# A change to a kernel

A Trainium2 kernel in raw Bass. Each change is traced through the code before it is run; then its result is given, and at the end why.

## The inputs

From the reference program:

~~~python
D_MODEL = 1024
BATCH = 1
SEQ = 512
DEPTH = 1
N_META = 16
CHUNK = 128
PAD = CHUNK - N_META
RET_HEADS = 4
RET_DK = D_MODEL // RET_HEADS
RET_DV = 2 * RET_DK
SB_HEADS = D_MODEL // 64
SB_DH = 64
D_FF = -(-8 * D_MODEL // (3 * 256)) * 256
ROPE_BASE = 10000.0
NORM_EPS = 1e-6
GN_EPS = 1e-5
PROJ_SPLIT = (
    RET_HEADS * RET_DK,
    RET_HEADS * RET_DK,
    RET_HEADS * RET_DV,
    RET_HEADS * RET_DV,
    SB_HEADS * SB_DH,
    SB_HEADS * SB_DH,
    SB_HEADS * SB_DH,
    D_MODEL,
    D_MODEL,
)
PROJ_WIDTH = sum(PROJ_SPLIT)
HEAD_DIM = 64
MIX_WIDTH = D_MODEL
W_A = MIX_WIDTH // 2
W_B = MIX_WIDTH - W_A
N_HEADS_A = W_A // HEAD_DIM
N_HEADS_B = W_B // HEAD_DIM
CONV_A_WIDTH = 3
CONV_B_WIDTH = 31
IN_PROJ_WIDTH = 3 * W_A + 2 * W_B
D_FF_2 = ((8 * D_MODEL // 3 + 255) // 256) * 256
RMS_EPS = 1e-6
LN_EPS = 1e-5
_drawn_inputs = setup_inputs
def setup_inputs(seed=0):
    out = dict(first_inputs(seed))
    for name, value in second_inputs(seed + 1).items():
        if name != "x":
            out[name + "_2"] = value
    return out
def setup_inputs(seed=0):
    import zlib
    import numpy as np
    out = dict(_drawn_inputs(seed))
    spreads = {}
    factors = {'norm_mix_post': 2.669,
     'norm_ffn_pre': 2.716,
     'norm_ffn_post': 12.965,
     'conv_b_bias_2': 43.416,
     'ln_b_gain_2': 155.24,
     'ln_b_bias_2': 200.0,
     'pre_mix_norm_2': 4.566,
     'post_mix_norm_2': 15.38,
     'pre_ffn_norm_2': 3.675,
     'post_ffn_norm_2': 17.784,
     'meta_tokens_2': 2.678}
    for name, (base, spread) in spreads.items():
        noise = np.random.default_rng([zlib.crc32(name.encode()), seed]).standard_normal(out[name].shape)
        drawn = base * np.exp(spread * noise) if base else spread * noise
        out[name] = __import__('jax').numpy.asarray(drawn.astype(out[name].dtype))
    for name, factor in factors.items():
        out[name] = (out[name] * factor).astype(out[name].dtype)
    return out
~~~

## The kernel

This version passes the check below. Parts that the changes do not touch are left out, as marked.

~~~python
from contextlib import ExitStack
import numpy as np
import concourse.bass as bass
from concourse import mybir
F32 = mybir.dt.float32
F32R = mybir.dt.float32r
ACT = mybir.ActivationFunctionType
ALU = mybir.AluOpType
P = 128
D = 1024
DT = D // P
SEQ = 512
META = 16
FULL = META + SEQ
HALF = FULL // 2
X_PITCH = 576
MROWS = 4 * META
UNIT = 2048
RET_HEADS, RET_DK, RET_DV = 4, 256, 512
QUADS = 4
SB_DH = 64
D_FF = 2816
FF_PAIRS = D_FF // 256
WA = WB = 512
CT = WA // P
# ... lines 26 to 29 left out
KEY_LEN = [SEQ - P * b for b in range(BLOCKS)]
PACKED = sum(KEY_LEN)
KEY_BANK = [0, 1, 2, 2]
KEY_COL = [0, 0, 0, 256]
PARTS = [(0, 0, 512), (1, 512, 384), (2, 896, 384)]
BLOCKED = -(2.0 ** 100)
RQ_W = 4 * (SEQ + FULL + 2 * META)
STRIPS = {"P": 2, "R": 4, "D": 8}
# ... lines 38 to 49 stand in the diff
        ("w_out", "P" * 4),
        ("ffn0", "PP"),
        ("ffn", "PPDPPD" * 5),
        ("ffn_end", "D"),
        ("conv_b", "PPPP"),
# ... lines 55 to 69 left out
class Place:
    def __init__(self, phase, i=0, per_u=0, per_s=0, depth=2, first=0):
        assert per_u % 2 == 0 and per_s % depth == 0
        self.depth = depth
        self.first = first
        self.phase = phase
        self.u0, self.s0 = START[phase]
        self.i, self.per_u, self.per_s = i, per_u, per_s
    def unit(self, j):
        return self.u0 + j - self.per_u * self.first + self.per_u * self.i
    def ring(self, j):
        return (self.u0 + j) % 2
    def loads(self, j):
        return (self.u0 + j) // 2 + 1 - (self.per_u // 2) * self.first + (self.per_u // 2) * self.i
    def strip(self, j):
        return self.s0 + j - self.per_s * self.first + self.per_s * self.i
    def four(self):
        assert self.s0 % 4 == 0
        return Place(self.phase, self.i, self.per_u, self.per_s, 4, self.first)
    def bank(self, j):
        return (self.s0 + j) % self.depth * max(1, 4 // self.depth)
class Steps:
    def __init__(self, sem, names):
        self.sem, self.names, self.n = sem, list(names), 0
        self.index = {x: k for k, x in enumerate(self.names)}
        assert len(self.index) == len(self.names)
    def at(self, name, i=0):
# ... lines 97 to 102 left out
def build(nc, units, xfm, meta2, consts, dec, vecs, out):
    ctx = ExitStack()
    def sb(name, shape, dt=F32, where=ctx, align=32):
        return where.enter_context(nc.sbuf_tensor(name, shape, dt, align_bytes=align))
    def sem(name):
        return ctx.enter_context(nc.semaphore(name))
# ... lines 109 to 112 left out
    acc = sb("acc", [P, DT, SEQ])
# ... lines 114 to 117 left out
    vec = sb("vec", [P, VEC_COLS])
    psum = ctx.enter_context(nc.psum_tensor("psum", [P, 8, 512], F32))
    rot = sb("rot", [P, 2, FULL])
    mixer = ExitStack()
    quad_small = ExitStack()
    KM_hi = sb("KM_hi", [P, MROWS], F32R, quad_small)
    KM_lo = sb("KM_lo", [P, MROWS], F32R, quad_small)
    VM = sb("VM", [P, 2, P], F32, quad_small)
    VM_hi = sb("VM_hi", [P, 2, P], F32R, quad_small)
    VM_lo = sb("VM_lo", [P, 2, P], F32R, quad_small)
    quad_small.close()
    sig = sb("sig", [P, 2, FULL], where=mixer)
    quad = ExitStack()
    Q_hi = sb("Q_hi", [P, 2, SEQ], F32R, quad)
    Q_lo = sb("Q_lo", [P, 2, SEQ], F32R, quad)
    K_hi = sb("K_hi", [P, 2, 2, FULL], F32R, quad)
    K_lo = sb("K_lo", [P, 2, 2, FULL], F32R, quad)
    V_hi = sb("V_hi", [P, 2 * BLOCKS, 3, SB_DH], F32R, quad)
# ... lines 136 to 143 left out
    a_lo = sb("a_lo", [P, PACKED], F32R, quad)
    m_f = sb("m_f", [P, SEQ], F32, quad)
    m_hi = sb("m_hi", [P, SEQ], F32R, quad)
    m_lo = sb("m_lo", [P, SEQ], F32R, quad)
    Y = sb("Y", [P, SEQ], F32, quad)
# ... lines 149 to 155 stand in the diff
    qk = ExitStack()
    RQ_hi = sb("RQ_hi", [P, 2, SEQ], F32R, qk)
# ... lines 158 to 206 left out
    consts_in = sem("consts_in")
    rot_in = sem("rot_in")
# ... lines 209 to 213 left out
    strip_free = sem("strip_free")
# ... lines 215 to 254 left out
    r_pe = Steps(sem("r_pe"), ["scores", "y", "mean", "var"])
    premixed = sem("premixed")
# ... lines 257 to 262 stand in the diff
    f_dve = Steps(sem("f_dve"), ["act0", "act1", "prod", "M_lo"])
    eps_ready = sem("eps_ready")
# ... lines 265 to 274 left out
    c_pe = Steps(sem("c_pe"), [f"{x}{t}" for x in ("mean", "var") for t in range(CT)])
# ... lines 276 to 278 left out
        for phase in ("ffn0", "ffn0_2"):
# ... lines 280 to 286 left out
    def strip_view(bank, width):
        if width == FULL:
            return psum[:, bank:bank + 2, 0:HALF]
        return psum[:, bank, 0:SEQ]
# ... lines 291 to 299 left out
    def loop(eng, n, body, peel=0):
        for i in range(peel):
            body(i)
        if peel == n:
            return
        with eng.Fori(peel, n) as i:
            body(i)
    block = ctx.enter_context(nc.Block())
    @block.sync
    def _(sync):
        for n in range(4):
            sync.dma_start(h[:, 2 * n:2 * n + 2, :].rearrange("p a b -> p (a b)"),
                           xfm[:, 2 * FULL * n:2 * FULL * (n + 1)]).then_inc(x_in[n], 16)
# ... lines 313 to 324 stand in the diff
            sync.dma_start(w_raw[slot][:, :], units[bass.ds(u, 1), :, :].rearrange("a p c -> (a p) c"))\
# ... lines 326 to 330 left out
        def loads(first, last):
# ... lines 332 to 334 left out
            def body(i):
                for slot in range(2):
                    load(first + 2 * i + slot, (first + slot) % 2)
# ... lines 338 to 358 left out
    def _(pool):
# ... lines 360 to 372 left out
        nc.gpsimd.memset(acc[:, :, :], 0.0).then_inc(memset_done, 1)
# ... lines 374 to 377 left out
        for n in range(2):
            pool.wait_ge(post_done, (2 * n + 1) * DT)
            nc.gpsimd.memset(acc[:, :, :], 0.0).then_inc(acc_zero, 1)
    @block.tensor
    def _(pe):
        def mm3(dst, w2, x2, first, last, sig=None):
# ... lines 384 to 386 left out
            if sig:
                m.then_inc(*sig)
        def take(at, s, after_wide=None):
            if after_wide is not None and after_wide < 3:
                pe.wait_ge(strip_free, at.strip(s) - (1, 2, 2)[after_wide])
            elif not (type(at.strip(s)) is int and at.strip(s) < at.depth):
                pe.wait_ge(strip_free, at.strip(s) + 1 - at.depth)
        def unit(at, j, s, kind, width, x, cs=None, ready=None, after_wide=False):
            pe.wait_ge(w_lo_ready, at.unit(j) + 1)
            w = [ring3(r[at.ring(j)], kind) for r in (w_hi, w_lo)]
            tiles = {"P": 8, "R": 4, "D": 2}[kind]
            cs = range(STRIPS[kind]) if cs is None else cs
            groups = [cs[:2]] + [[c] for c in cs[2:]] if ready else [[c] for c in cs]
            halves = [(0, HALF), (HALF, FULL)] if width == FULL else [(META, FULL)]
            for group in groups:
                for c in group:
                    take(at, s + c, c if after_wide else None)
                for k in range(tiles):
                    if ready and group is groups[0]:
                        pe.wait_ge(*ready(k))
                    for c in group:
                        for n, (a, b) in enumerate(halves):
                            end = k == tiles - 1 and n == len(halves) - 1
                            mm3(psum[:, at.bank(s + c) + n, 0:b - a], [y[:, k, c * P:(c + 1) * P] for y in w],
                                x(k, a, b), k == 0, k == tiles - 1, (strip_done, 1) if end else None)
        def counted(sem, before):
            return lambda k: (sem, before + k + 1)
        def from_x(k, a, b):
# ... lines 415 to 435 left out
        def keep_warm(n, bank=5):
            for _ in range(n):
                nc.tensor.matmul(psum[:, bank, 0:P], ones[:, :], ones[:, :], start=True, stop=True)
# ... lines 439 to 445 left out
        def value_strip(at, j, s, half, meta):
            pe.wait_ge(w_lo_ready, at.unit(j) + 1)
# ... lines 448 to 457 left out
            if half == 0:
                rows = meta.stop - meta.start
# ... lines 460 to 465 left out
        def key_strip(at, j, s, ready=None, first=False):
            pe.wait_ge(w_lo_ready, at.unit(j) + 1)
# ... lines 468 to 479 left out
        def scores(t, r, at, s, g):
            pe.wait_ge(strip_free, at.strip(s) + 1)
            if not (type(g) is int and g == 0):
                pe.wait_ge(hd_act.sem, hd_act.at("a_part2", g - 1))
            for b in range(BLOCKS):
                dst = psum[:, 4 + KEY_BANK[b], KEY_COL[b]:KEY_COL[b] + KEY_LEN[b]]
# ... lines 486 to 529 left out
            mm3(psum[:, 3, :], split(VM_hi, VM_lo, ALL, t, ALL), (m_hi[:, :], m_lo[:, :]), False, True,
                mk_pe.step("y_meta"))
# ... lines 532 to 538 stand in the diff
            meta_logs(0, p, g)
            scores(0, 1, at, 1, g + 1)
            pe.wait_ge(v_dve.sem, v_dve.at("VM_lo", i))
            pe.wait_ge(strip_free, at.strip(1) + 1)
# ... lines 543 to 551 left out
            y = seq_of(Y_hi, Y_lo)
            if has_d:
# ... lines 554 to 574 stand in the diff
                scores(0, 0, at, ns + 1, g + 4)
            meta_outputs(1, p + 1)
            if has_next:
                meta_scores(0, p + 2)
        at = Place("quad_start")
# ... lines 580 to 585 left out
        quad_body(Place("quad_first"), 0, False, True)
        with pe.Fori(1, QUADS - 1) as i:
            quad_body(Place("quads", i, 4, 14, first=1), i, True, True)
        quad_body(Place("quad_last"), QUADS - 1, True, False)
# ... lines 590 to 600 stand in the diff
                for t in range(2):
                    mm3(psum[:, 4 + KEY_BANK[b], KEY_COL[b]:KEY_COL[b] + KEY_LEN[b]],
# ... lines 603 to 649 left out
        at = Place("head0")
# ... lines 651 to 657 left out
        def out_product(phase, x, n, ready=None):
# ... lines 659 to 664 left out
        def ffn(tag, n):
            def up_first(at, ready):
                for j in range(2):
                    pe.wait_ge(w_lo_ready, at.unit(j) + 1)
# ... lines 669 to 700 left out
        at = Place("conv_b")
        for j in range(4):
            unit(at, j, 2 * j, "P", FULL, from_x, None, counted(x_lo_ready, 2 * DT) if j == 0 else None)
        at = Place("conv_a")
# ... lines 705 to 707 left out
        at = Place("w_out2_a")
# ... lines 709 to 720 left out
        at = Place("w_out2_b").four()
# ... lines 722 to 729 left out
    def _(act):
        def a(out_, in_, f, **kw):
            return nc.scalar.activation(out_, in_, f, **kw)
        def split_hi(at, j):
            act.wait_ge(w_loaded[at.ring(j)], 16 * (at.loads(j) + 1))
            a(place_of(at.unit(j) + 2, at.ring(j))[0], w_raw[at.ring(j)][:, :], ACT.Copy).then_inc(w_hi_ready, 1)
        def strips(at, s, n=1):
            act.wait_ge(strip_done, at.strip(s) + n)
        def norm(n, src, width, k_split=None, first=None):
# ... lines 739 to 752 left out
            if width == FULL:
                dst, ps = wide(std[:, :]), psum[:, 6:8, 0:HALF]
            else:
                dst, ps = std[:, 0:SEQ], psum[:, 6, :]
# ... lines 757 to 759 left out
            a(dst, ps, ACT.Ln, scale=1.0 / D, bias=g_col(eps, 0)).then_inc(std_ready, 1)
            act.wait_ge(std_ready, 2 * n + 1)
            a(dst, dst, ACT.Exp, scale=-0.5).then_inc(std_ready, 1)
# ... lines 763 to 769 left out
        def squares(n, tile, width, ready, then=None):
            def src(k):
                ready(k)
                dst = sq[:, k % 2, 0:width]
                if k == 0 and n % 4:
                    dst = sq_sum if n % 2 else h_sq[:, :]
                a(dst, tile(k), ACT.Square).then_inc(sq_done, 1)
# ... lines 777 to 779 left out
        def use(functions):
# ... lines 781 to 787 stand in the diff
        def softplus(g):
# ... lines 789 to 809 left out
        def meta_softplus(p):
            act.wait_ge(mk_pe.sem, mk_pe.at("m_scores", p))
            a(m_f[0:MROWS, :], psum[0:MROWS, 7, :], ACT.Abs).then_inc(*mk_act.step("m_abs"))
            act.wait_ge(mk_act.sem, mk_act.at("m_abs", p))
            a(m_f[0:MROWS, :], m_f[0:MROWS, :], ACT.Exp, scale=-1.0).then_inc(*mk_act.step("m_exp"))
            act.wait_ge(mk_act.sem, mk_act.at("m_exp", p))
            a(m_f[0:MROWS, :], m_f[0:MROWS, :], ACT.Ln, bias=g_col("one", 0)[0:MROWS]).then_inc(*mk_act.step("m_ln"))
            act.wait_ge(mk_dve.sem, mk_dve.at("m_sp", p))
            a(m_hi[0:MROWS, :], m_f[0:MROWS, :], ACT.Copy).then_inc(*mk_act.step("m_hi"))
        def meta_weights(p):
            act.wait_ge(mk_pe.sem, mk_pe.at("m_rows", p))
            a(m_f[0:MROWS, :], psum[0:MROWS, 7, :], ACT.Exp).then_inc(*mk_act.step("am_exp"))
            act.wait_ge(mk_act.sem, mk_act.at("am_exp", p))
            a(m_hi[0:MROWS, :], m_f[0:MROWS, :], ACT.Copy).then_inc(*mk_act.step("am_hi"))
        def key_hi(t, at, s, p):
            strips(at, s)
            for r in range(2):
                own = slice(SB_DH * r, SB_DH * (r + 1))
                a(wide(K_hi[own, t, r, :]), strip_view(at.bank(s), FULL)[own], ACT.Copy)\
                    .then_inc(*qk_act.step(f"K_hi{r}"))
        def query_hi(t, at, s):
            strips(at, s)
            a(Q_hi[:, t, :], psum[:, at.bank(s), :], ACT.Copy, scale=SB_DH ** -0.5).then_inc(*qk_act.step("Q_hi"))
        def value_hi(at, half):
# ... lines 834 to 837 left out
            if half == 0:
                act.wait_ge(strip_free, at.strip(0) + 1)
                a(VM_hi[0:MROWS, :, :], VM[0:MROWS, :, :], ACT.Copy).then_inc(*v_act.step("VM_hi"))
        def y_hi(t, p):
            act.wait_ge(y_out, p + 1)
# ... lines 843 to 849 stand in the diff
                y_hi(1, p - 1)
# ... lines 851 to 853 left out
            split_hi(at, 0)
# ... lines 855 to 859 left out
            softplus(g + 2)
# ... lines 861 to 869 stand in the diff
                key_hi(0, at, ns, p + 2)
            weights(g + 3)
# ... lines 872 to 879 stand in the diff
          as_f32(X_lo[:, :, 0:META]).unsqueeze(2).broadcast_to([P, DT, 2, META]), ACT.Copy).then_inc(quad_ready, 1)
        a(XM[:, :, 2 * META:3 * META], as_f32(X_hi[:, :, 0:META]), ACT.Copy).then_inc(quad_ready, 1)
        act.wait_ge(ones_ready, 1)
        for x in (V_hi, V_lo):
            a(x[:, :, 1, :], ones[:, 0:SB_DH].unsqueeze(1).broadcast_to([P, 2 * BLOCKS, SB_DH]), ACT.Copy,
# ... lines 885 to 892 left out
        y_hi(1, 2 * QUADS - 1)
        at = Place("quad_end")
        strips(at, 7)
        split_hi(at, 0)
# ... lines 897 to 912 stand in the diff
                a(hi[:, t, :], turned[:, t, 0:width], ACT.Copy).then_inc(*t_act.step(f"R{x.upper()}_hi{t}"))
        def gate_hi(at, m):
            strips(at, 8 + m)
            a(gate[:, m, 0:SEQ], strip_view(at.bank(8 + m), SEQ), ACT.Sigmoid).then_inc(strip_free, 1)
        def head_body(at, i, has_next):
# ... lines 918 to 942 left out
            else:
                act.wait_ge(strip_free, at.strip(8))
# ... lines 945 to 979 left out
        at = Place("head0")
# ... lines 981 to 988 left out
        at = Place("head_out")
        for k in range(DT):
            act.wait_ge(mixed, k + 1)
            a(X_hi[:, k, META:FULL], acc[:, k, :], ACT.Copy).then_inc(m_split_hi, 1)
            if k % 4 == 3:
                split_hi(at, k // 4)
        def product_norm(phase, n):
# ... lines 996 to 1001 left out
            norm(n, squares(n, lambda k: acc[:, k, :], SEQ,
                            lambda k: act.wait_ge(strip_free, at.strip(k) + 1), next_weights), SEQ)
# ... lines 1004 to 1011 left out
        def ffn(tag, n):
            def gate_up(at, j, s, i, split=True):
                for c in range(2):
                    act.wait_ge(strip_free, at.strip(s + c) + 1)
                    a(silu_a[:, c, :], gate_in[:, c, :], ACT.Sigmoid).then_inc(*f_act.step(f"sig{c}"))
# ... lines 1017 to 1049 left out
        at = Place("conv_b")
        def take(at, s, n, f, dst, free=None):
            for c in range(2):
# ... lines 1053 to 1055 left out
                if n == FULL:
                    a(wide(dst[:, c, :]), strip_view(at.bank(s + c), FULL), f).then_inc(strip_free, 1)
                else:
                    a(dst[:, c, :], strip_view(at.bank(s + c), SEQ), f).then_inc(strip_free, 1)
        for half in range(2):
            take(at, 4 * half, FULL, ACT.Sigmoid, conv_sig, (c_dve.sem, c_dve.at("glu1")) if half else None)
# ... lines 1062 to 1064 left out
        at = Place("conv_a")
# ... lines 1066 to 1074 left out
        at = Place("w_out2_a")
        for j in range(2):
            for m in range(4 * j, 4 * j + 4):
                strips(at, m)
                a(acc[:, m, :], strip_view(at.bank(m), SEQ), ACT.Copy).then_inc(strip_free, 1)
# ... lines 1080 to 1086 left out
        act.wait_ge(c_pe.sem, c_pe.at(f"var{CT - 1}"))
# ... lines 1088 to 1091 left out
        def z_hi(t):
            act.wait_ge(c_dve.sem, c_dve.at(f"yb{t}"))
            a(y2_hi[:, CT + t, :], z[:, t, :], ACT.Copy).then_inc(*c_act.step(f"zhi{t}"))
# ... lines 1095 to 1104 left out
        at = Place("w_out2_b")
# ... lines 1106 to 1112 left out
        norm(5, squares(5, lambda k: acc[:, k, :], SEQ,
                        lambda k: act.wait_ge(strip_free, at.strip(k) + 1), next_weights), SEQ)
# ... lines 1115 to 1117 left out
    def _(dve):
        v = nc.vector
        def split_lo(at, j):
            dve.wait_ge(w_hi_ready, at.unit(j) + 3)
            hi, lo = place_of(at.unit(j) + 2, at.ring(j))
            v.tensor_tensor(lo, w_raw[at.ring(j)][:, :], as_f32(hi), ALU.subtract).then_inc(w_lo_ready, 1)
        def strips(at, s, n=1):
            dve.wait_ge(strip_done, at.strip(s) + n)
        def stt(out_, in0, scalar, in1, op0, op1):
            return v.scalar_tensor_tensor(out=out_, in0=in0, scalar=scalar, in1=in1, op0=op0, op1=op1)
        def norm_split(n, s, width, gain):
# ... lines 1129 to 1134 left out
            for k in range(DT):
                if k >= 2:
                    dve.wait_ge(x_lo_ready, DT * s + k - 1)
                stt(normed[:, k % 2, 0:width], h[:, k, cols], g_col(gain, k), std[:, 0:width],
                    ALU.mult, ALU.mult).then_inc(norm_scaled, 1)
# ... lines 1140 to 1142 left out
        def norm_add(n, p, gain, then=None):
            dve.wait_ge(std_ready, 2 * n + 2)
            for k in range(DT):
                stt(normed[:, k % 2, 0:SEQ], acc[:, k, :], g_col(gain, k), std[:, 0:SEQ],
                    ALU.mult, ALU.mult).then_inc(norm_scaled, 1)
# ... lines 1148 to 1158 left out
        def add_squares(n, k):
# ... lines 1160 to 1162 left out
            dst = sq_sum if n % 2 else h_sq[:, :]
            v.tensor_tensor(dst, dst, sq[:, k % 2, 0:SEQ], ALU.add).then_inc(sq_added, 1)
        def add_and_split(n, s, post, pre, at):
            def split(k):
                dve.wait_ge(x_hi_ready, DT * s + k + 1)
                stt(X_lo[:, k, META:FULL], h[:, k, META:FULL], g_col(pre, k), as_f32(X_hi[:, k, META:FULL]),
                    ALU.mult, ALU.subtract).then_inc(x_lo_ready, 1)
# ... lines 1170 to 1173 left out
            split_lo(at, 1)
        for u in range(2):
            first_split(u)
        dve.wait_ge(vec_in, 16)
# ... lines 1178 to 1184 stand in the diff
            for n in (1, 2, 0):
                bank, off, w = PARTS[n]
# ... lines 1187 to 1207 left out
        def meta_softplus(p):
            dve.wait_ge(mk_act.sem, mk_act.at("m_ln", p))
            stt(m_f[0:MROWS, :], psum[0:MROWS, 7, :], 0.0, m_f[0:MROWS, :], ALU.max, ALU.add).then_inc(*mk_dve.step("m_sp"))
            dve.wait_ge(mk_act.sem, mk_act.at("m_hi", p))
            v.tensor_tensor(m_lo[0:MROWS, :], m_f[0:MROWS, :], as_f32(m_hi[0:MROWS, :]), ALU.subtract).then_inc(*mk_dve.step("m_lo"))
        def meta_weights(p):
            dve.wait_ge(mk_act.sem, mk_act.at("am_hi", p))
            v.tensor_tensor(m_lo[0:MROWS, :], m_f[0:MROWS, :], as_f32(m_hi[0:MROWS, :]), ALU.subtract).then_inc(*mk_dve.step("am_lo"))
# ... lines 1216 to 1223 left out
        def key_lo(t, at, s, p):
            for r in range(2):
                own = slice(SB_DH * r, SB_DH * (r + 1))
# ... lines 1227 to 1232 left out
            dve.wait_ge(strip_free, at.strip(s) + 1)
# ... lines 1234 to 1236 left out
            v.tensor_copy(KM_lo[:, :].rearrange("p (h r m) -> p h r m", h=2, r=2),
                          as_f32(K_lo[:, t, :, 0:META]).unsqueeze(1).broadcast_to(twice)).then_inc(km_ready, 1)
# ... lines 1239 to 1242 left out
        def value_lo(at, half, i):
            dve.wait_ge(v_act.sem, v_act.at(f"V_hi{half}", i))
            blocks = (slice(None), slice(4 * half, 4 * half + 4), slice(0, 3, 2), slice(None))
            ins = v.tensor_tensor(V_lo[blocks],
                                  psum[:, at.bank(half), :].rearrange("p (a r c) -> p a r c", r=2, c=SB_DH),
                                  as_f32(V_hi[blocks]), ALU.subtract)
            if half:
                ins.then_inc(strip_free, 1)
# ... lines 1251 to 1258 stand in the diff
                .then_inc(*v_dve.step("VM_lo"))
        def add_up(dst, at, s, ms, norm=None):
            for n, m in enumerate(ms):
                strips(at, s + n)
                v.tensor_tensor(dst[:, m, :], dst[:, m, :], strip_view(at.bank(s + n), SEQ), ALU.add)\
                    .then_inc(strip_free, 1)
                if norm and m == 1 and norm % 4 == 3:
                    dve.wait_ge(sq_done, DT * norm + 1)
                    dve.wait_ge(eps_ready, norm // 4 + 1)
                    v.tensor_tensor(sq_sum, sq_sum, eps_v[:, :], ALU.add).then_inc(eps_added, 1)
                    dve.wait_ge(eps_added, norm // 4 + 1)
                if norm and m > 1:
# ... lines 1271 to 1277 stand in the diff
                y_lo(1, p - 1)
            value_lo(at, 0, i)
# ... lines 1280 to 1285 left out
            query_lo(1, at, 3, p + 1)
# ... lines 1287 to 1293 stand in the diff
            split_lo(at, 1)
# ... lines 1295 to 1312 stand in the diff
        key_lo(0, at, 0, 0)
        query_lo(0, at, 1, 0)
        split_lo(at, 0)
        quad_body(Place("quad_first"), 0, False, True)
# ... lines 1317 to 1319 left out
        quad_body(Place("quad_last"), QUADS - 1, True, False)
        y_lo(1, 2 * QUADS - 1)
        at = Place("quad_end")
# ... lines 1323 to 1335 stand in the diff
            strips(at, s)
            v.tensor_tensor(fold(turned[:, 0, 0:width]), strip_view(at.bank(s), width), cos, ALU.mult)\
                .then_inc(*t_dve.step(f"{x}_cos"))
            v.tensor_tensor(fold(turned[:, 1, 0:width]), strip_view(at.bank(s), width), sin, ALU.mult)\
                .then_inc(strip_free, 1)
        def second_tile(x, s, width, at, i, hi, lo):
            fold = wide if width == FULL else (lambda ap: ap)
            cos, sin = (fold(rot[:, n, FULL - width:]) for n in range(2))
# ... lines 1344 to 1347 left out
            v.tensor_tensor(fold(spare[1]), strip_view(at.bank(s), width), cos, ALU.mult).then_inc(strip_free, 1)
# ... lines 1349 to 1351 left out
            dve.wait_ge(strip_free, at.strip(s) + 1)
# ... lines 1353 to 1365 left out
        def head_body(at, i, has_next):
# ... lines 1367 to 1385 left out
            for b in range(BLOCKS):
                v.tensor_tensor(S_f[:, KEY_OFF[b]:KEY_OFF[b] + KEY_LEN[b]],
                                psum[:, 4 + KEY_BANK[b], KEY_COL[b]:KEY_COL[b] + KEY_LEN[b]],
                                decay[:, 0, 0:KEY_LEN[b]], ALU.mult).then_inc(*r_dve.step(f"S{b}"))
# ... lines 1390 to 1421 left out
            v.tensor_tensor(RY[:, :, :], RY[:, :, :], silu_g[:, :, :], ALU.mult).then_inc(*r_dve.step("yg"))
# ... lines 1423 to 1436 left out
            for e in range(4):
                v.tensor_tensor(RY[:, e, :], RY[:, e, :], r_std[:, :], ALU.mult).then_inc(*r_dve.step(f"z{e}"))
# ... lines 1439 to 1449 left out
            else:
                for n in range(3):
                    ms = range(3 * n, min(3 * n + 3, DT))
                    for m in ms:
                        dve.wait_ge(strip_free, at.strip(8 + m) + 1)
                        v.tensor_tensor(ret[:, m, :], ret[:, m, :], gate[:, m, 0:SEQ], ALU.mult)\
                            .then_inc(gate_used, 1)
                    for m in ms:
                        dve.wait_ge(gate_used, DT + m + 1)
                        v.tensor_tensor(acc[:, m, :], acc[:, m, :], ret[:, m, :], ALU.add).then_inc(premixed, 1)
                    split_lo(at, 5 + n)
        at = Place("head0")
# ... lines 1462 to 1470 left out
        gates("gate_b", lambda m, gate: v.tensor_tensor(acc[:, m, :], acc[:, m, :], gate, ALU.mult)
              .then_inc(gate_used, 1))
# ... lines 1473 to 1476 left out
        at = Place("head_out").four()
# ... lines 1478 to 1575 left out
        def gated_linear(half):
            at = Place("conv_b")
            dve.wait_ge(strip_free, at.strip(4 * half + 3) + 1)
# ... lines 1579 to 1581 left out
        def short_conv(half):
            at, o = Place("conv_a"), 6 * half
            dve.wait_ge(strip_free, at.strip(o + 3) + 1)
# ... lines 1585 to 1598 left out
        def y_a(half):
            at, o = Place("conv_a"), 6 * half
            dve.wait_ge(strip_free, at.strip(o + 5) + 1)
# ... lines 1602 to 1643 left out
        dve.wait_ge(c_pe.sem, c_pe.at(f"mean{CT - 1}"))
        for t in range(CT):
            stt(z[:, t, :], psum[:, 4, :], -1.0 / WB, z[:, t, :], ALU.mult, ALU.add).then_inc(*c_dve.step(f"zc{t}"))
# ... lines 1647 to 1649 left out
        for t in range(CT):
            v.tensor_tensor(z[:, t, :], z[:, t, :], std[:, 0:SEQ], ALU.mult).then_inc(*c_dve.step(f"zn{t}"))
# ... lines 1652 to 1662 left out
        at = Place("w_out2_b").four()
        for j in range(2):
            split_lo(at, j)
        dve.wait_ge(strip_free, at.strip(0))
# ... lines 1667 to 1672 left out
    ctx.close()
def z_done(t):
# ... lines 1675 to 1693 stand in the diff
    cos, sin = np.cos(ang), np.sin(ang)
    cm = np.zeros((P, N_CMAT, P), np.float32)
    cm[:, C_IDENT] = ident
    cm[:, C_BLOCKED] = np.where(i[:, None] < i[None, :], 0.0, BLOCKED)
    cm[:, C_TRI] = np.where(i[:, None] >= i[None, :], -1.0, 0.0)
    cm[:, C_ALL] = -1.0
    same = (i[:, None] < 2 * META) & (head[:, None] == head[None, :])
# ... lines 1701 to 1707 stand in the diff
    u = np.arange(SEQ)
    for n in range(RET_HEADS):
        diff = u[None, :] - i[:, None]
        dec[n, :, 0] = np.where(diff >= 0, np.exp(log_g[n] * np.maximum(diff, 0)), 0.0) * scale
        dec[n, :2 * META, 1] = np.exp(log_g[n] * (u[None, :] + META - i[:2 * META, None] % META)) * scale
    return consts, dec.reshape(RET_HEADS, P, 2 * SEQ).astype(np.float32)
def lay_out(inp):
    def P_unit(w, c):
        return w[:, c:c + 256].reshape(8, P, 256).transpose(1, 0, 2).reshape(P, UNIT)
    def R_unit(w, r, c):
        return w[r:r + 512, c:c + 512].reshape(4, P, 512).transpose(1, 0, 2).reshape(P, UNIT)
    def D_unit(w, r):
        return w[r:r + 256, :].reshape(2, P, 1024).transpose(1, 0, 2).reshape(P, UNIT)
    w_in, w_ret, w_sb, w_out = (inp[n][0] for n in ("w_in", "w_ret_out", "w_sb_out", "w_out"))
    w_fi, w_fo, w_in2, w_out2 = (inp[n][0] for n in ("w_ffn_in", "w_ffn_out", "w_in_2", "w_out_2"))
    w_g, w_u, w_d = (inp[n][0] for n in ("w_gate_2", "w_up_2", "w_down_2"))
    rq, rk, rv, rg, sq, sk, sv, ga, gb = np.cumsum([0, 1024, 1024, 2048, 2048, 1024, 1024, 1024, 1024])
    L = []
    def pair(t):
        return P_unit(np.concatenate([w_in[:, o + P * t:o + P * (t + 1)] for o in (sk, sq)], axis=1), 0)
# ... lines 1728 to 1740 stand in the diff
            L += [P_unit(w_in, o + 512 * n + c) for o in (rv, rg) for c in (0, 256)]
    L += [P_unit(w_out, 256 * k) for k in range(4)]
# ... lines 1743 to 1758 left out
    def tiles(a):
        n = a.shape[0]
        return a.T.reshape(-1, P, n).transpose(1, 0, 2).reshape(P, -1)
    xfm = tiles(np.concatenate([inp["meta_tokens"], inp["x"][0]], axis=0))
    meta2 = tiles(inp["meta_tokens_2"])
# ... lines 1764 to 1775 stand in the diff
    import concourse.bacc as _bacc
    from concourse.bass_utils import run_bass_kernel_spmd as _run
    laid = lay_out({k: np.asarray(x) for k, x in inputs.items()})
# ... lines 1779 to 1789 left out
~~~

## The check

Each version is built for the chip and then run in the instruction-level simulator with its race detector on. The run must end, and the outputs must be finite and agree with the reference within bounds. A version can fail by a data race, a semaphore race, a deadlock, NaN or inf, wrong values, a read of memory that it has not written, or a refusal by the build. The simulator fills memory that was never written with NaN and refuses most reads of bytes that still belong to an earlier tile.

## Change 1, to the kernel above

~~~diff
--- before.py
+++ after.py
@@ -38,12 +38,12 @@
 def plan():
     phases = [
         ("quad_start", "P"),
-        ("quad_first", "PPP"),
+        ("quad_first", "PPPP"),
         ("quads", "PPDP" * (QUADS - 2)),
-        ("quad_last", "PPD"),
+        ("quad_last", "PPDP"),
         ("quad_end", "D"),
         ("head0", "PP"),
-        ("gate_b", "P" * 4),
+        ("gate_b", "PP"),
         ("heads", "PPPPPPRR" * 3),
         ("head_last", "PPPPPPPP"),
         ("head_out", "RR"),
@@ -149,7 +149,7 @@
     Y_hi = sb("Y_hi", [P, 2, SEQ], F32R, quad)
     Y_lo = sb("Y_lo", [P, 2, SEQ], F32R, quad)
     cmat = sb("cmat", [P, N_CMAT, P], F32R, quad)
-    mask_v = sb("mask_v", [P, P], F32, quad)
+    logit = sb("logit", [P, 4, SEQ], F32, quad)
     quad.close()
     head = ExitStack()
     ret = sb("ret", [P, DT, SEQ], F32, head)
@@ -257,6 +257,7 @@
     mixed = sem("mixed")
     quad_ready = sem("quad_ready")
     gate_used = sem("gate_used")
+    logit_gate = sem("logit_gate")
     m_split_hi = sem("m_split_hi")
     m_split_lo = sem("m_split_lo")
     f_act = Steps(sem("f_act"), ["sig0", "sig1", "M_hi"])
@@ -313,12 +314,11 @@
             if n == 0:
                 sync.dma_start(vec[:, :], vecs).then_inc(vec_in, 16)
         def constant(dst, n):
-            sync.dma_start(dst, consts[:, CONST[n]:CONST[n + 1]]).then_inc(rot_in if n == 1 else consts_in, 16)
+            sync.dma_start(dst, consts[:, CONST[n]:CONST[n + 1]]).then_inc(rot_in if n == 0 else consts_in, 16)
         sync.dma_start(w_raw[0][:, :], units[0, :, :]).then_inc(w_loaded[0], 16)
-        constant(mask_v[:, :], 0)
-        constant(acc[:, 0:2, :].rearrange("p a b -> p (a b)")[:, 0:N_CMAT * P], 2)
+        constant(acc[:, 0:2, :].rearrange("p a b -> p (a b)")[:, 0:N_CMAT * P], 1)
         sync.dma_start(w_raw[1][:, :], units[1, :, :]).then_inc(w_loaded[1], 16)
-        constant(rot[:, :, :].rearrange("p a b -> p (a b)"), 1)
+        constant(rot[:, :, :].rearrange("p a b -> p (a b)"), 0)
         def load(u, slot):
             sync.wait_ge(w_hi_ready, u - 1)
             sync.wait_ge(w_lo_ready, u - 1)
@@ -532,7 +532,7 @@
         def quad_body(at, i, has_d, has_next):
             g, p = 4 * i, 2 * i
             dj, ds = 2, 4
-            nj, ns = (3, 12) if has_d else (2, 4)
+            nj, ns = 3, 12 if has_d else 6
             value_strip(at, 0, 0, 0, slice(0, MROWS))
             logs(g)
             value_strip(at, 0, 1, 1, None)
@@ -554,21 +554,21 @@
                 pe.wait_ge(y_lo_ready, p)
                 unit(at, dj, ds, "D", SEQ, y, range(4))
             else:
-                keep_warm(24, 2)
+                unit(at, dj, ds, "P", SEQ, from_x, [0])
             logs(g + 2)
             if has_d:
                 unit(at, dj, ds, "D", SEQ, y, range(4, 8))
+            else:
+                unit(at, dj, ds, "P", SEQ, from_x, [1])
             meta_logs(0, p + 1, g + 2)
             scores(1, 1, at, 3, g + 3)
             outputs(1, 0, g + 2, p + 1)
             if has_next:
                 key_strip(at, nj, ns)
             else:
-                pe.wait_ge(strip_free, at.strip(11) + 1)
-                keep_warm(20, 2)
+                unit(at, nj, ns, "P", SEQ, from_x, [0])
             logs(g + 3)
-            if has_next:
-                unit(at, nj, ns, "P", SEQ, from_x, [1])
+            unit(at, nj, ns, "P", SEQ, from_x, [1])
             meta_logs(1, p + 1, g + 3)
             outputs(1, 1, g + 3, p + 1)
             if has_next:
@@ -590,11 +590,9 @@
         pe.wait_ge(y_lo_ready, 2 * QUADS)
         unit(Place("quad_end"), 0, 0, "D", SEQ, seq_of(Y_hi, Y_lo))
         def gates(phase):
-            def body(i):
-                at = Place(phase, i, 2, 4)
-                for j in range(2):
-                    unit(at, j, 2 * j, "P", SEQ, from_x)
-            loop(pe, 2, body)
+            at = Place(phase)
+            for j in range(2):
+                unit(at, j, 2 * j, "P", SEQ, from_x)
         def ret_scores(i):
             pe.wait_ge(t_dve.sem, t_dve.at("k_meta", i))
             for b in range(BLOCKS):
@@ -781,7 +779,7 @@
             act.preload_act_table_set({"ln, exp": "natural_log_exp_and_others",
                                        "sigmoid": "sigmoid_and_others"}[functions])
         norm(0, squares(0, lambda k: h[:, k, :], FULL, lambda k: act.wait_ge(x_in[k // 2], 16)), FULL, 0)
-        act.wait_ge(consts_in, 16 * 2)
+        act.wait_ge(consts_in, 16)
         a(cmat[:, :, :].rearrange("p a b -> p (a b)"), acc[:, 0:2, :].rearrange("p a b -> p (a b)")[:, 0:N_CMAT * P],
           ACT.Copy).then_inc(cmat_ready, 1)
         H1, H0 = slice(SEQ, PACKED), slice(0, SEQ)
@@ -843,7 +841,7 @@
             a(Y_hi[:, t, :], Y[:, :], ACT.Copy).then_inc(y_hi_ready, 1)
         def quad_body(at, i, has_d, has_next):
             g, p = 4 * i, 2 * i
-            nj, ns = (3, 12) if has_d else (2, 4)
+            nj, ns = 3, 12 if has_d else 6
             softplus(g)
             meta_softplus(p)
             if has_d:
@@ -861,9 +859,8 @@
             split_hi(at, 1)
             meta_softplus(p + 1)
             weights(g + 2)
-            if has_d:
-                strips(at, 11)
-                split_hi(at, 2)
+            strips(at, ns - 1)
+            split_hi(at, 2)
             y_hi(0, p)
             softplus(g + 3)
             if has_next:
@@ -872,8 +869,8 @@
             if has_next:
                 query_hi(0, at, ns + 1)
             meta_weights(p + 1)
-            if has_next:
-                split_hi(at, nj)
+            strips(at, ns + 1)
+            split_hi(at, nj)
         at = Place("quad_start")
         act.wait_ge(x_lo_ready, DT)
         a(XM[:, :, 0:2 * META].rearrange("p k (r m) -> p k r m", r=2),
@@ -897,16 +894,17 @@
         def gates(phase):
             use("sigmoid")
             act.wait_ge(strip_free, START[phase][1])
-            def body(i):
-                at = Place(phase, i, 2, 4)
-                for j in range(2):
-                    for c in range(2):
-                        strips(at, 2 * j + c)
-                        if i or j:
-                            act.wait_ge(gate_used, 4 * i + 2 * j + c - 1)
-                        a(sig[:, c, 0:SEQ], strip_view(at.bank(2 * j + c), SEQ), ACT.Sigmoid).then_inc(strip_free, 1)
-                    split_hi(at, j)
-            loop(act, 2, body, 2)
+            at = Place(phase)
+            for m in range(DT):
+                if m >= 2:
+                    act.wait_ge(gate_used, m - 1)
+                if m < 4:
+                    a(sig[:, m % 2, 0:SEQ], logit[:, m, :], ACT.Sigmoid).then_inc(logit_gate, 1)
+                    continue
+                strips(at, m - 4)
+                a(sig[:, m % 2, 0:SEQ], strip_view(at.bank(m - 4), SEQ), ACT.Sigmoid).then_inc(strip_free, 1)
+                if m % 2:
+                    split_hi(at, m // 2 - 2)
         def turned_hi(x, hi, width, i):
             for t in range(2):
                 act.wait_ge(t_dve.sem, t_dve.at(f"{x}_r{t + 1}", i))
@@ -1178,7 +1176,7 @@
         for n in range(4):
             dve.wait_ge(x_in[n], 16)
         norm_split(0, 0, FULL, "pre_mix")
-        dve.wait_ge(consts_in, 16 * 2)
+        dve.wait_ge(consts_in, 16)
         def softplus(g, first=None, then=None):
             if first:
                 first()
@@ -1251,8 +1249,10 @@
                 return
             ins.then_inc(*v_dve.step("V_lo0"))
             own = slice(0, MROWS)
-            v.tensor_tensor(VM[own, :, :], psum[own, at.bank(0) + 1, 0:2 * P].rearrange("p (t c) -> p t c", t=2),
-                            mask_v[own, :].unsqueeze(1).broadcast_to([MROWS, 2, P]), ALU.mult)\
+            of_head = vec[own, VEC["head_rows"]:VEC["head_rows"] + 2]
+            v.tensor_tensor(VM[own, :, :].rearrange("p t (r c) -> p t r c", r=2),
+                            psum[own, at.bank(0) + 1, 0:2 * P].rearrange("p (t r c) -> p t r c", t=2, r=2),
+                            of_head.unsqueeze(1).unsqueeze(3).broadcast_to([MROWS, 2, 2, SB_DH]), ALU.mult)\
                 .then_inc(strip_free, 1)
             dve.wait_ge(v_act.sem, v_act.at("VM_hi", i))
             v.tensor_tensor(VM_lo[own, :, :], VM[own, :, :], as_f32(VM_hi[own, :, :]), ALU.subtract)\
@@ -1271,7 +1271,10 @@
                     add_squares(norm, m - 1)
         def quad_body(at, i, has_d, has_next):
             g, p = 4 * i, 2 * i
-            nj, ns = (3, 12) if has_d else (2, 4)
+            nj, ns = 3, 12 if has_d else 6
+            def take_logit(n, s):
+                strips(at, s)
+                v.tensor_copy(logit[:, n, :], strip_view(at.bank(s), SEQ)).then_inc(strip_free, 1)
             softplus(g)
             meta_softplus(p)
             if has_d:
@@ -1287,7 +1290,7 @@
             meta_weights(p)
             y_take(p)
             softplus(g + 2, has_d and (lambda: add_up(acc, at, 4, range(2))),
-                     has_d and (lambda: add_up(acc, at, 6, range(2, 4))))
+                     (lambda: add_up(acc, at, 6, range(2, 4))) if has_d else (lambda: take_logit(0, 4)))
             meta_softplus(p + 1)
             if has_d:
                 add_up(acc, at, 8, range(4, 6))
@@ -1295,18 +1298,23 @@
             weights(g + 2)
             if has_d:
                 add_up(acc, at, 10, range(6, 8))
-                split_lo(at, 2)
+            else:
+                take_logit(1, 5)
+            split_lo(at, 2)
             y_lo(0, p)
             softplus(g + 3)
             if has_next:
                 key_lo(0, at, ns, p + 2)
+            else:
+                take_logit(2, ns)
             weights(g + 3)
             if has_next:
                 query_lo(0, at, ns + 1, p + 2)
+            else:
+                take_logit(3, ns + 1)
             meta_weights(p + 1)
             y_take(p + 1)
-            if has_next:
-                split_lo(at, nj)
+            split_lo(at, nj)
         dve.wait_ge(quad_ready, 4)
         dve.wait_ge(keys_padded, 8)
         at = Place("quad_start")
@@ -1323,13 +1331,15 @@
         add_up(acc, at, 0, range(8))
         split_lo(at, 0)
         def gates(phase, use_gate):
-            for j in range(4):
-                at = Place(phase)
-                for c in range(2):
-                    m = 2 * j + c
-                    dve.wait_ge(strip_free, at.strip(m) + 1)
-                    use_gate(m, sig[:, c, 0:SEQ])
-                split_lo(at, j)
+            at = Place(phase)
+            for m in range(DT):
+                if m < 4:
+                    dve.wait_ge(logit_gate, m + 1)
+                else:
+                    dve.wait_ge(strip_free, at.strip(m - 4) + 1)
+                use_gate(m, sig[:, m % 2, 0:SEQ])
+                if m in (5, 7):
+                    split_lo(at, m // 2 - 2)
         def first_tile(x, s, width, at):
             fold = wide if width == FULL else (lambda ap: ap)
             cos, sin = (fold(rot[:, n, FULL - width:]) for n in range(2))
@@ -1675,19 +1685,18 @@
     return 2 * TAPS_B * (t // 2) + 2 * TAPS_B - 1 + t % 2
 C_IDENT, C_BLOCKED, C_TRI, C_ALL, C_TRI_META, C_ROWS = 0, 1, 2, 3, 4, 5
 N_CMAT = 7
-CONST = np.cumsum([0, P, 2 * FULL, N_CMAT * P]).tolist()
+CONST = np.cumsum([0, 2 * FULL, N_CMAT * P]).tolist()
 VEC, VEC_COLS = {}, 0
 for _name, _n in (("norm_eps", 1), ("no_eps", 1), ("eps_v", 1), ("gn_eps", 1), ("ln_eps", 1), ("one", 1), ("pre_mix", 8), ("post_mix", 8),
                   ("pre_ffn", 8), ("post_ffn", 8), ("pre_mix2", 8), ("post_mix2", 8), ("pre_ffn2", 8),
                   ("post_ffn2", 8), ("conv_a_w", CT * TAPS_A), ("conv_b_w", CT * TAPS_B), ("conv_b_bias", CT),
-                  ("ln_gain", CT), ("ln_bias", CT)):
+                  ("ln_gain", CT), ("ln_bias", CT), ("head_rows", 2)):
     VEC[_name] = VEC_COLS
     VEC_COLS += _n
 def constants():
     i = np.arange(P)
     ident = np.eye(P, dtype=np.float32)
     head = i % (2 * META) // META
-    mask_v = np.where((i[:, None] < MROWS) & (head[:, None] == i[None, :] // SB_DH), 1, 0).astype(np.float32)
     half = RET_DK // 2
     inv = np.float32(10000.0) ** (-np.arange(half, dtype=np.float32) / np.float32(half))
     ang = (np.arange(FULL, dtype=np.float32)[None, :] * inv[:, None]).astype(np.float32)
@@ -1701,7 +1710,7 @@
     cm[:, C_TRI_META] = np.where(same & (i[:, None] % META >= i[None, :] % META), -1.0, 0.0)
     for j in range(2):
         cm[:, C_ROWS + j] = np.where(head[None, :] == j, -1.0, 0.0)
-    consts = np.concatenate([mask_v, cos, sin, cm.reshape(P, -1)], axis=1).astype(np.float32)
+    consts = np.concatenate([cos, sin, cm.reshape(P, -1)], axis=1).astype(np.float32)
     log_g = np.log1p(-(2.0 ** (-5.0 - np.arange(RET_HEADS))))
     scale = RET_DK ** -0.5
     dec = np.zeros((RET_HEADS, P, 2, SEQ))
@@ -1728,13 +1737,13 @@
     L.append(pair(0))
     for q in range(QUADS):
         L += [P_unit(w_in, sv + 256 * q), pair(2 * q + 1)]
-        L += [D_unit(w_sb, 256 * (q - 1))] if q else []
-        L += [pair(2 * q + 2)] if q < QUADS - 1 else []
+        L += [D_unit(w_sb, 256 * (q - 1)) if q else P_unit(w_in, gb)]
+        L += [pair(2 * q + 2) if q < QUADS - 1 else P_unit(w_in, gb + 256)]
     L.append(D_unit(w_sb, 256 * (QUADS - 1)))
     for n in range(RET_HEADS + 1):
         L += [P_unit(w_in, o + 256 * n) for o in (rq, rk)] if n < RET_HEADS else []
         if n in (0, RET_HEADS):
-            L += [P_unit(w_in, (ga if n else gb) + 256 * k) for k in range(4)]
+            L += [P_unit(w_in, (ga if n else gb) + 256 * k) for k in range(0 if n else 2, 4)]
         if n:
             L += [R_unit(w_ret, 512 * (n - 1), c) for c in (0, 512)]
         if n < RET_HEADS:
@@ -1764,12 +1773,14 @@
     col = lambda a: a.reshape(-1, P).T
     const = lambda x: np.full((P, 1), x, np.float32)
     taps = lambda w: w.T.reshape(CT, P, -1).transpose(1, 0, 2).reshape(P, -1)
+    rows = np.arange(P)[:, None]
+    head_rows = np.where((rows < MROWS) & (rows % (2 * META) // META == np.arange(2)[None, :]), 1, 0).astype(np.float32)
     vecs = np.concatenate(
         [const(NORM_EPS), const(0.0), const(NORM_EPS * NORM_EPS * D / P), const(GN_EPS), const(LN_EPS), const(1.0)]
         + [col(inp[n][0]) for n in ("norm_mix_pre", "norm_mix_post", "norm_ffn_pre", "norm_ffn_post",
                                     "pre_mix_norm_2", "post_mix_norm_2", "pre_ffn_norm_2", "post_ffn_norm_2")]
         + [taps(inp["conv_a_w_2"][0]), taps(inp["conv_b_w_2"][0])]
-        + [col(inp[n][0]) for n in ("conv_b_bias_2", "ln_b_gain_2", "ln_b_bias_2")], axis=1)
+        + [col(inp[n][0]) for n in ("conv_b_bias_2", "ln_b_gain_2", "ln_b_bias_2")] + [head_rows], axis=1)
     consts, dec = constants()
     return dict(units=units, xfm=xfm, meta2=meta2, consts=consts, dec=dec, vecs=vecs)
 def kernel(**inputs):
~~~

### Trace

1. The hunks, in order.
- `plan()`: quad_first gains a P, quad_last gains a P, gate_b drops from four P to two.
- `mask_v` [P,P] leaves `quad`; `logit` [P,4,SEQ] takes its place.
- New semaphore `logit_gate`.
- Sync: mask DMA gone; rot becomes constant 0, cmat constant 1.
- PE `quad_body`: `nj, ns`; both `keep_warm` calls become gate strips. PE `gates` is one pass of two units.
- ACT: consts wait 16; `quad_body` splits made unconditional; `gates` reads `logit` for m<4.
- DVE: consts wait 16; VM mask from `vec`; `take_logit`; splits; `gates`.
- Host: CONST, `head_rows`, unit order.

2. Unit and strip totals. Before: units 1+3+8+3+1+2+4=22, strips 2+6+28+12+8+4+8=68. After: 1+4+8+4+1+2+2=22 and 2+8+28+14+8+4+4=68. So `heads` starts at the same unit and strip. New starts (unit, strip): quad_first (1,2), quads (5,10), quad_last (13,38), quad_end (17,52), head0 (18,60), gate_b (20,64). Ring parity flips in quads (5 instead of 4), but `ring` and `loads` are both computed from `u0`.

3. Does the unit list agree? q=0 lays sv, pair 1, gb, pair 2. q=1 and 2 lay sv, pair, D, pair. q=3 lays sv, pair 7, D(512), gb+256. Then comes D(768), rq and rk, and `range(0 if n else 2, 4)` gives gb+512 and gb+768. This matches PPPP, PPDP, PPDP, D, PP, PP. At n=4 the ga group still has four units. Logits 0 to 3 cover tiles 0 to 3 and gate_b covers 4 to 7, in the order `gates` uses.

4. `nj, ns = 3, 12 if has_d else 6` parses as (3, 12 or 6). quad_first: unit 2 gives strips 4,5 and unit 3 gives strips 6,7. quad_last: strips 12,13.

5. Banks at depth 2. quad_first s0=2: strip 4 bank 0, 5 bank 2, 6 bank 0, 7 bank 2. The FULL-width key strip 6 takes banks 0 and 1, as strip 2 does; strip 12 in quads, (10+12)%2=0, does likewise. In the quads no FULL strip reaches bank 3, where `y_meta` accumulates. Gate strips are SEQ wide.

6. Weight splits: `split_hi(at, j)` prepares unit(j)+2. quad_first j=0..3 makes units 3 to 6; quads 7 to 14; quad_last 15 to 18; quad_end 19; head0 20,21; gate_b j=0,1 (m=5,7 through `m // 2 - 2`) 22,23. There is no gap and no repeat. Is a slot overwritten before PE has read it? `strips(at, ns - 1)` waits strip 5 (or 11) before split 2, and `strips(at, ns + 1)` waits strip 7 (or 13) before split 3. DVE's `split_lo` waits `w_hi_ready` at unit+3, behind ACT's split. That is ordered.

7. Could PE and DVE deadlock in quad_first? PE: strip 4, `logs(g + 2)`, strip 5, `scores`, `outputs(1, 0, ...)`, key strip 6. DVE runs `take_logit(0, 4)` as softplus's `then`, and strip 4 precedes the logs that need softplus. Strip 5's take needs only strip 3 free. `take_logit(1, 5)` follows `weights(g + 2)`, whose logs precede strip 5 on PE. Strip 6 needs strip 4 freed and strip 7 needs strip 5 freed; both happen in DVE's earlier work. There is no cycle on the printed order.

8. quad_last: strip 12's take waits `strip_free` at strip(11), so strip 10 is free; strip 13's at strip(12), so strip 11 is free. Both come from `add_up(acc, at, 10, ...)`. PE issues strip 12 before `logs(g + 3)`; DVE takes it after softplus(g+3). Strip 13 follows those logs and is taken after weights(g+3). The removed wait, strip(11)+1, guarded bank 2 for `keep_warm`; strip 13's take now guards that bank.

9. `strip_free`: do two engines race on counts? Quad strips are freed by DVE in strip order, including `take_logit`. ACT waits `START[phase][1]`=64 before its first gate increment, and adds four, reaching 68. DVE waits strip(m-4)+1, that is 65 to 68. The counts are ordered.

10. `logit` data: DVE writes all four tiles and increments `strip_free` on each copy, so ACT's wait for 64 covers their completion. ACT increments `logit_gate` to 4; DVE waits m+1. Slot m%2 of `sig` is reused after `gate_used` >= m-1: m=2 waits 1, m=4 waits 3, m=7 waits 6. `gate_used` still ends at 8, which the later `DT + m + 1` expects. The mixed `logit_gate` and `strip_free` handoff at m=4 is safe, since `sig` slot 0 waits for use 2.

11. `logit` belongs to `quad`, whose bytes are handed to `head`, yet ACT reads it after head0. Is it overwritten first? `ret` is 16384 bytes, then `RQ_hi` opens `qk`; the q and k tiles with meta come to `RQ_W`*4=17152, ending near 33536 from the start. `logit` is last in `quad`: the printed sizes alone ahead of it are Q 8192, K 16896, V_hi 6144, a_lo 5120, m_* 6144, Y 2048, Y_hi and Y_lo 8192, cmat 3584, together 56320, plus left-out ones. So the rotated q and k outputs sit below it. Where `turned`, `spare` and `decay` lie, and what the decay DMA waits for, is in left-out lines. DVE writes after `gates` follow `logit_gate` 4. No printed line shows an overlap.

12. Space: `quad` grows 7680 bytes. The total cannot be formed from the printed lines.

13. VM mask: `of_head` is [64,2], expanded to [64,2,2,64] with zero steps. Output and PSUM input are the same shape, three free dims. One operand is in PSUM, which the Trainium skill allows for VectorE (at most one tensor input there). `head_rows` equals the old mask, rows<64 and rows%32//16 == r. DVE waited `vec_in` 16. The column is appended last both in VEC and in `vecs`.

14. Constants: CONST=[0,1056,1952]; rot is 2*528=1056 wide and cmat 896. `consts_in` gets one increment of 16 and both printed waits ask 16; `rot_in` follows n==0. They agree.

15. Weighing: counters, ring, unit order and handoffs agree through the first, middle and last quad. The riskiest new access is ACT's read of `logit` after head0; `act.wait_ge(strip_free, START[phase][1])` closes its producer side, while the overlay rests partly on unseen allocations. A pass is forecast, with overlay and space as the remaining doubt.

Verdict before the run: it passes the check (chance of passing: 77 in 100).

### Result

The version passed the check. It also gave the right result on a Trainium2 chip.

## Why change 1 passed

A near version failed with a data race:

~~~text
RaceCondition: Single-core race (core 0)
WRITE(mask_v) without proper synchronization with prior op WRITE(h) that updates x_in0 to 16, but this WRITE only waited on x_in0 >= 0. Both are SDMA packets (numbered per (queue, engine) ring, over the whole run, in the order their producers registered them): prior is packets on HWDGE queue of SP (qSPDynamicHW) engines 0,1,2,3,4,5,6,7,8,9,10,11,12,13,14,15 (#0 on engine 0); current is packets on HWDGE queue of SP (qSPDynamicHW) engines 0,1,2,3,4,5,6,7,8,9,10,11,12,13,14,15 (#6 on engine 0): same ring (engine 0), but no packet from #0 up to (not including) #6 carries DMB or WB, and a bit on th [cut]
[cut]
~~~

From that version to this one (the hunks that bear on the fault; 2 others are left out):

~~~diff
--- before.py
+++ after.py
@@ -126,5 +126,4 @@
     VM_hi = sb("VM_hi", [P, 2, P], F32R, quad_small)
     VM_lo = sb("VM_lo", [P, 2, P], F32R, quad_small)
-    mask_v = sb("mask_v", [P, P], F32, quad_small)
     quad_small.close()
     sig = sb("sig", [P, 2, FULL], where=mixer)
@@ -316,10 +315,9 @@
                 sync.dma_start(vec[:, :], vecs).then_inc(vec_in, 16)
         def constant(dst, n):
-            sync.dma_start(dst, consts[:, CONST[n]:CONST[n + 1]]).then_inc(rot_in if n == 1 else consts_in, 16)
+            sync.dma_start(dst, consts[:, CONST[n]:CONST[n + 1]]).then_inc(rot_in if n == 0 else consts_in, 16)
         sync.dma_start(w_raw[0][:, :], units[0, :, :]).then_inc(w_loaded[0], 16)
-        constant(mask_v[:, :], 0)
-        constant(acc[:, 0:2, :].rearrange("p a b -> p (a b)")[:, 0:N_CMAT * P], 2)
+        constant(acc[:, 0:2, :].rearrange("p a b -> p (a b)")[:, 0:N_CMAT * P], 1)
         sync.dma_start(w_raw[1][:, :], units[1, :, :]).then_inc(w_loaded[1], 16)
-        constant(rot[:, :, :].rearrange("p a b -> p (a b)"), 1)
+        constant(rot[:, :, :].rearrange("p a b -> p (a b)"), 0)
         def load(u, slot):
             sync.wait_ge(w_hi_ready, u - 1)
@@ -782,5 +780,5 @@
                                        "sigmoid": "sigmoid_and_others"}[functions])
         norm(0, squares(0, lambda k: h[:, k, :], FULL, lambda k: act.wait_ge(x_in[k // 2], 16)), FULL, 0)
-        act.wait_ge(consts_in, 16 * 2)
+        act.wait_ge(consts_in, 16)
         a(cmat[:, :, :].rearrange("p a b -> p (a b)"), acc[:, 0:2, :].rearrange("p a b -> p (a b)")[:, 0:N_CMAT * P],
           ACT.Copy).then_inc(cmat_ready, 1)
@@ -1179,5 +1177,5 @@
             dve.wait_ge(x_in[n], 16)
         norm_split(0, 0, FULL, "pre_mix")
-        dve.wait_ge(consts_in, 16 * 2)
+        dve.wait_ge(consts_in, 16)
         def softplus(g, first=None, then=None):
             if first:
@@ -1252,6 +1250,8 @@
             ins.then_inc(*v_dve.step("V_lo0"))
             own = slice(0, MROWS)
-            v.tensor_tensor(VM[own, :, :], psum[own, at.bank(0) + 1, 0:2 * P].rearrange("p (t c) -> p t c", t=2),
-                            mask_v[own, :].unsqueeze(1).broadcast_to([MROWS, 2, P]), ALU.mult)\
+            of_head = vec[own, VEC["head_rows"]:VEC["head_rows"] + 2]
+            v.tensor_tensor(VM[own, :, :].rearrange("p t (r c) -> p t r c", r=2),
+                            psum[own, at.bank(0) + 1, 0:2 * P].rearrange("p (t r c) -> p t r c", t=2, r=2),
+                            of_head.unsqueeze(1).unsqueeze(3).broadcast_to([MROWS, 2, 2, SB_DH]), ALU.mult)\
                 .then_inc(strip_free, 1)
             dve.wait_ge(v_act.sem, v_act.at("VM_hi", i))
@@ -1686,10 +1686,10 @@
 C_IDENT, C_BLOCKED, C_TRI, C_ALL, C_TRI_META, C_ROWS = 0, 1, 2, 3, 4, 5
 N_CMAT = 7
-CONST = np.cumsum([0, P, 2 * FULL, N_CMAT * P]).tolist()
+CONST = np.cumsum([0, 2 * FULL, N_CMAT * P]).tolist()
 VEC, VEC_COLS = {}, 0
 for _name, _n in (("norm_eps", 1), ("no_eps", 1), ("eps_v", 1), ("gn_eps", 1), ("ln_eps", 1), ("one", 1), ("pre_mix", 8), ("post_mix", 8),
                   ("pre_ffn", 8), ("post_ffn", 8), ("pre_mix2", 8), ("post_mix2", 8), ("pre_ffn2", 8),
                   ("post_ffn2", 8), ("conv_a_w", CT * TAPS_A), ("conv_b_w", CT * TAPS_B), ("conv_b_bias", CT),
-                  ("ln_gain", CT), ("ln_bias", CT)):
+                  ("ln_gain", CT), ("ln_bias", CT), ("head_rows", 2)):
     VEC[_name] = VEC_COLS
     VEC_COLS += _n
@@ -1775,4 +1774,6 @@
     const = lambda x: np.full((P, 1), x, np.float32)
     taps = lambda w: w.T.reshape(CT, P, -1).transpose(1, 0, 2).reshape(P, -1)
+    rows = np.arange(P)[:, None]
+    head_rows = np.where((rows < MROWS) & (rows % (2 * META) // META == np.arange(2)[None, :]), 1, 0).astype(np.float32)
     vecs = np.concatenate(
         [const(NORM_EPS), const(0.0), const(NORM_EPS * NORM_EPS * D / P), const(GN_EPS), const(LN_EPS), const(1.0)]
@@ -1780,5 +1781,5 @@
                                     "pre_mix_norm_2", "post_mix_norm_2", "pre_ffn_norm_2", "post_ffn_norm_2")]
         + [taps(inp["conv_a_w_2"][0]), taps(inp["conv_b_w_2"][0])]
-        + [col(inp[n][0]) for n in ("conv_b_bias_2", "ln_b_gain_2", "ln_b_bias_2")], axis=1)
+        + [col(inp[n][0]) for n in ("conv_b_bias_2", "ln_b_gain_2", "ln_b_bias_2")] + [head_rows], axis=1)
     consts, dec = constants()
     return dict(units=units, xfm=xfm, meta2=meta2, consts=consts, dec=dec, vecs=vecs)
~~~

The easiest place to break was the head mask for `VM`. Once `logit` takes `mask_v`'s place in `quad`, the mask needs other bytes that a start-of-run DMA may fill. This version removes the buffer and its DMA. `head_rows` becomes two more columns of `vec`, which `sb` allocates on the kernel-long `ctx`, and arrives with the existing load that increments `vec_in`. DVE passes `dve.wait_ge(vec_in, 16)` before `of_head` is read.

The near version put `mask_v` in `quad_small`, whose bytes are reused after `quad_small.close()`, and filled it by `constant(mask_v[:, :], 0)`. The message names that write against the load of `h` signalled on `x_in0`, with no wait between them. The rule comes from the message: being on the same SP ring does not order the two writes. The DMA page agrees that completion semaphores, not queue position, give that order.

How the bytes of `mask_v` and `h` come to meet cannot be read from the printed lines, since the allocation of `h` is left out. The earlier passing kernel issued the same unwaited DMA, and with `mask_v` in `quad` no race was reported; for that write, the buffer's place is what the near version changed.

In the rest, ACT's `act.wait_ge(strip_free, START[phase][1])` orders the reads of `logit` after the DVE copies. Reuse of `sig` waits on `gate_used`.

The trace in hindsight. Steps 13 and 14 come closest to the place the near version exposes: the `vec` columns equal the old mask, DVE waits `vec_in` 16, and `consts_in` now counts one DMA of 16. Neither asks whether the early constant DMAs land on bytes of another load, which is what the near version failed on. Step 15 named `logit` as the riskiest access instead; its producer side does close by the quoted wait at 64.

Step 11 left the `logit` overlay partly to left-out allocations, and step 12 could not form the space total. The result settles both for the build and the simulated run. The correct chip output supports the values, but not each ordering on its own.

To carry over. When a buffer filled by a start-of-run DMA is moved to make room, check which other loads its new bytes overlap and which completion semaphore orders them; sharing one SP queue does not order the writes of two loads.
